# A change to a kernel

A Trainium2 kernel in raw Bass. Each change is traced through the code before it is run; then its result is given, and at the end why.

## The inputs

From the reference program:

~~~python
D_MODEL = 1024
BATCH = 1
SEQ = 256
DEPTH = 4
GRID_W = 64
CTX_LEN = 256
N_MIXERS = 3
D_FF = 4 * D_MODEL
RMS_EPS = 1e-6
ROPE_BASE = 10000.0
Q_BLOCK = 128
FOURIER_GROUPS = 4
DIFF_HEADS = D_MODEL // 128
DIFF_HEAD_DIM = D_MODEL // (2 * DIFF_HEADS)
DIFF_V_DIM = 2 * DIFF_HEAD_DIM
MLA_HEADS = 16
MLA_NOPE_DIM = 64
MLA_ROPE_DIM = 32
MLA_V_DIM = 64
MLA_Q_RANK = 256
MLA_KV_RANK = 128
MLA_DOWN = MLA_Q_RANK + MLA_KV_RANK + MLA_ROPE_DIM
N_FOURIER = (DEPTH + 2) // 3
N_DIFF = (DEPTH + 1) // 3
N_MLA = DEPTH // 3
DEPTH_2 = 1
N_META = 16
MIX_WIDTH = D_MODEL
POOL_WIDTH = MIX_WIDTH // 2
POOL_WINDOWS = (2, 4, 8, 16)
N_POOL_GROUPS = 4
POOL_GROUP = POOL_WIDTH // N_POOL_GROUPS
GLA_HEADS = 4
GLA_VDIM = MIX_WIDTH - POOL_WIDTH
GLA_HEAD_V = GLA_VDIM // GLA_HEADS
GLA_KDIM = GLA_VDIM // 2
GLA_HEAD_K = GLA_KDIM // GLA_HEADS
GATE_RANK = 16
GATE_NORMALIZER = 16.0
CHUNK = 64
N_GROUPS = 4
EXPERTS_PER_GROUP = 4
N_EXPERTS = N_GROUPS * EXPERTS_PER_GROUP
EPS = 1e-6
def setup_inputs(seed=0):
    out = dict(first_inputs(seed))
    for name, value in second_inputs(seed + 1).items():
        if name != "x":
            out[name + "_2"] = value
    return out
def setup_inputs(seed=0):
    import zlib
    import numpy as np
    out = dict(_drawn_inputs(seed))
    spreads = {}
    factors = {'diff_lambda_q1': 7.6,
     'diff_subln_g': 3.131,
     'mla_q_norm_g': 8.0,
     'mla_kv_norm_g': 8.0,
     'b_router_group_2': 21.829,
     'b_router_expert_2': 4.819}
    for name, (base, spread) in spreads.items():
        noise = np.random.default_rng([zlib.crc32(name.encode()), seed]).standard_normal(out[name].shape)
        drawn = base * np.exp(spread * noise) if base else spread * noise
        out[name] = __import__('jax').numpy.asarray(drawn.astype(out[name].dtype))
    for name, factor in factors.items():
        out[name] = (out[name] * factor).astype(out[name].dtype)
    return out
~~~

## The kernel

This version passes the check below. Parts that the changes do not touch are left out, as marked.

~~~python
from contextlib import ExitStack
import numpy as np
import concourse.bass as bass
from concourse import mybir
F32 = mybir.dt.float32
F32R = mybir.dt.float32r
ACT = mybir.ActivationFunctionType
ALU = mybir.AluOpType
AX = mybir.AxisListType
P = 128
D = 1024
KT = D // P
LAT = 256
CTX = 256
TOK = LAT + CTX
# ... lines 16 to 25 left out
HALF = 64
O_BATCH = 4
MLA_HEADS = 16
# ... lines 29 to 34 left out
RING = 4
RAW = 4
AHEAD = RING - 1
BANKS = 4
ATTENTION_BANKS = {"diff": (4, 5, 6, 7), "mla": (5, 6, 7)}
PANEL = KT * P
# ... lines 41 to 60 left out
        self.at = {}
# ... lines 62 to 64 left out
        self.at[name] = {"unit": len(self.units), "panel": len(self.panels), "tile": len(self.tiles), "aux": len(self.aux)}
# ... lines 66 to 76 left out
                    free = ("tile_done", len(self.tiles) + free + 1)
# ... lines 78 to 91 left out
    for turn in range(HEADS):
        h = turn - 1
        on = h >= 0
# ... lines 95 to 104 left out
    last = HEADS - 1
# ... lines 106 to 120 left out
    for turn in range(MLA_HEADS + 1):
# ... lines 122 to 137 left out
    for turn in range(MLA_HEADS - 1):
# ... lines 139 to 238 left out
def build_program(nc, a, out):
    ctx = ExitStack()
    sems = {}
    def s(name):
        if name not in sems:
            sems[name] = ctx.enter_context(nc.semaphore(name))
        return sems[name]
    with ctx:
        base = 16512
        at = {}
        def sb(name, shape, dtype=F32, over=None):
            nonlocal base
            size = int(np.prod(shape[1:])) * 4
            size = (size + 31) // 32 * 32
            if over is None:
                place, base = base, base + size
            else:
                place = over
            at[name] = place
            return nc.alloc_sbuf_tensor_at(name, list(shape), dtype, offset=place)
        X = sb("x", [P, KT, TOK])
        H_hi = sb("h_hi", [P, KT, TOK], F32R)
        H_lo = sb("h_lo", [P, KT, TOK], F32R)
# ... lines 262 to 264 left out
        W_hi = [sb(f"w_hi{r}", [P, PANEL], F32R) for r in range(RING)]
        W_lo = [sb(f"w_lo{r}", [P, PANEL], F32R) for r in range(RING)]
        w_raw = [sb(f"w_raw{r}", [P, KT, 2, P]) for r in range(RAW)]
        ident = sb("ident", [P, P])
        ones = sb("ones", [P, P])
# ... lines 270 to 283 left out
        norm_buf = [sb(f"norm{r}", [P, TOK]) for r in range(6)]
# ... lines 285 to 310 left out
        pt_hi, pt_lo = sb("pt_hi", [P, 6, LAT], F32R), sb("pt_lo", [P, 6, LAT], F32R)
# ... lines 312 to 320 left out
        rope32 = sb("rope32", [P, 2, LAT])
        kr_f = sb("kr_f", [P, TOK])
        ckv_f = sb("ckv_f", [P, TOK])
        kr_step = sb("kr_step", [P, TOK])
# ... lines 325 to 327 left out
        ckv_hi, ckv_lo = sb("ckv_hi", [P, TOK], F32R), sb("ckv_lo", [P, TOK], F32R)
        mq_f = sb("mq_f", [P, LAT])
        mq_hi, mq_lo = sb("mq_hi", [P, LAT], F32R), sb("mq_lo", [P, LAT], F32R)
        mk_hi = [sb(f"mk_hi{j}", [P, TOK], F32R) for j in range(2)]
# ... lines 332 to 338 stand in the diff
        assert base <= 229344, base
        base = work
# ... lines 341 to 398 left out
        psum = [ctx.enter_context(nc.psum_tensor(f"bank{b}", [P, 512], F32)) for b in range(8)]
        bank = psum[:BANKS]
# ... lines 401 to 403 left out
        sum_ps = psum[7]
# ... lines 405 to 594 left out
        def _(pool):
            pool.memset(ident[:, :], 0.0).then_inc(s("const"), 1)
            pool.memset(ones[:, :], 1.0).then_inc(s("const"), 1)
# ... lines 598 to 606 left out
            def swap_rotary(u, n):
# ... lines 608 to 615 left out
                        for b in range(2):
                            ins = pool.tensor_copy(y[:, :, :, b, :], x[:, :, :, 1 - b, :])
# ... lines 618 to 623 stand in the diff
                pool.affine_select(out=sc[:, 2 * i:2 * i + 2, :, :].rearrange("p h n c -> p (h n) c"),
                                   in_=sc[:, 2 * i:2 * i + 2, :, :].rearrange("p h n c -> p (h n) c"),
# ... lines 626 to 628 left out
        def _(act):
            def split_hi(n, i=None, tiles=0, raws=0):
                if isinstance(i, int):
                    n, i = n + i * MLP_TILES, None
                unit, place, _ = PLAN.panels[n]
                _, slot, value = PLAN.units[unit]
                act.wait_ge(s(f"raw_in{slot}"), later(value, i, raws))
                if n >= RING:
                    name, freed = PLAN.panels[n - RING][2]
                    act.wait_ge(s(name), later(freed, i, tiles))
                act.activation(W_hi[n % RING][:, :].rearrange("p (k c) -> p k c", c=P),
                               w_raw[slot][:, :, place, :], ACT.Copy).then_inc(s("w_hi"), 1)
            def square(name, n_cols, k, x_done=None):
# ... lines 642 to 648 left out
                act.activation(norm_buf[k % 2][:, c], X[:, k, c], ACT.Square).then_inc(s("sq"), 1)
# ... lines 650 to 701 left out
                        act.wait_ge(s("tile_done"), t + 1)
# ... lines 703 to 709 left out
                        act.wait_ge(s("tile_done"), t + 1)
# ... lines 711 to 728 left out
                            act.wait_ge(s("tile_done"), later(t0 + j + 1, b, MLP_TILES))
# ... lines 730 to 744 left out
            act.wait_ge(s("tile_done"), 1)
# ... lines 746 to 751 left out
                act.wait_ge(s("tile_done"), t0 + k + 1)
                act.activation(X[:, k, :], bank[(t0 + k) % BANKS][:, :], ACT.Copy).then_inc(s("x_cols"), 1)
            t0 = PLAN.at["vecs"]["tile"]
            act.wait_ge(s("tile_done"), t0 + 1)
# ... lines 756 to 773 left out
            def exps(h, tiles):
                def scaled(qt):
                    n = TOK if qt < 2 else CTX
                    act.wait_ge(s("z_mix"), 4 * h + qt + 1)
                    act.activation(p_raw[qt % 2][1][:, 0:n], p_raw[qt % 2][1][:, 0:n], ACT.Identity,
                                   scale=z_mix[:, 2 * qt + 1:2 * qt + 2]).then_inc(s("p_scaled"), 1)
                for qt in tiles:
                    n = TOK if qt < 2 else CTX
                    for j in range(2):
                        i = 2 * qt + j
                        act.wait_ge(s("neg_max"), 8 * h + i + 1)
                        if 4 * h + qt >= 2:
                            act.wait_ge(s("p_mix"), 4 * h + qt - 1)
                        _, ps = attention_tile("diff", "score", h, i)
                        act.activation(p_raw[qt % 2][j][:, 0:n], ps[:, 0:n], ACT.Exp,
                                       bias=neg_max[:, i:i + 1], accum_out=z[:, i:i + 1]).then_inc(s("p_exp"), 1)
                    if qt > tiles[0]:
                        scaled(qt - 1)
                scaled(tiles[-1])
            def diff_attention():
# ... lines 794 to 796 left out
                    act.wait_ge(s("tile_done"), t + 1)
# ... lines 798 to 802 left out
                def turn_weights(h):
                    for i in range(3):
                        done, ps = attention_tile("diff", "turn_p", h, i)
                        act.wait_ge(s("aux_done"), done)
                        act.activation(pt_hi[:, 2 * i:2 * i + 2, :].rearrange("p a b -> p (a b)"), ps[:, :],
                                       ACT.Copy).then_inc(s("pt_hi"), 1)
# ... lines 809 to 813 left out
                def head_output(h):
# ... lines 815 to 820 left out
                    act.activation(G_hi[:, h, :], o_g[:, :], ACT.Copy).then_inc(s("o_hi"), 1)
# ... lines 822 to 832 left out
                for turn in range(HEADS):
                    h = turn - 1
                    on = h >= 0
# ... lines 836 to 845 stand in the diff
                        turn_weights(h)
                    for j, (dst, src) in enumerate(((q_hi, q_f), (k_hi, k_f))):
                        act.wait_ge(s("roped"), 2 * turn + j + 1)
                        act.activation(dst[:, :], src[:, :], ACT.Copy).then_inc(s("qk_hi"), 1)
                    split_hi(p0 + 3 * turn + 2 + AHEAD)
                    if ready == 0:
                        output_roots(0, O_BATCH)
                    take(turn, 2, v_f)
                    if ready >= 0:
                        head_output(ready)
                    if on:
                        head_rows(h)
                    done, ps = attention_tile("diff", "turn_v", turn)
                    act.wait_ge(s("aux_done"), done)
# ... lines 860 to 867 stand in the diff
                for h in range(O_BATCH, last):
                    head_output(h)
# ... lines 870 to 877 left out
            def down_outputs():
                t0, p0 = PLAN.at["mlad"]["tile"], PLAN.at["mlad"]["panel"]
                ps = [bank[(t0 + j) % BANKS] for j in range(4)]
                split_hi(p0 + AHEAD)
                act.wait_ge(s("tile_done"), t0 + 1)
                act.activation(norm_buf[1][:, :], ps[0][:, :], ACT.Square).then_inc(s("down_sq"), 1)
                act.wait_ge(s("tile_done"), t0 + 2)
                act.activation(kr_f[:, :], ps[1][:, :], ACT.Copy).then_inc(s("kr_f"), 1)
# ... lines 886 to 891 stand in the diff
                    act.wait_ge(s("tile_done"), t0 + 3 + k)
# ... lines 893 to 907 stand in the diff
                    t = t0 + MLA_TILE_AT[what, i]
                    act.wait_ge(s("tile_done"), t + 1)
                    return bank[t % BANKS]
                def query(h):
                    act.wait_ge(s("mla_q"), h + 1)
                    act.activation(mq_hi[:, :], mq_f[:, :], ACT.Copy).then_inc(s("qk_hi"), 1)
                def keys(pair):
                    ps = made("k", pair)
                    for j in range(2):
                        half = slice(j * HALF, (j + 1) * HALF)
                        act.activation(mk_hi[j][half, :], ps[half, :], ACT.Copy).then_inc(s("mla_k_hi"), 1)
                def values(i):
                    ps = made("v", i)
                    act.activation(mv_hi[:, i % 4, 512 * (i // 4):512 * (i // 4 + 1)], ps[:, :], ACT.Copy).then_inc(s("v_hi"), 1)
# ... lines 922 to 924 left out
                for turn in range(MLA_HEADS + 2):
                    on = turn < MLA_HEADS
                    if on:
                        for i in range(2):
# ... lines 929 to 935 left out
                            act.activation(mp_raw[turn % 2][i][:, :], ps[:, :], ACT.Exp, bias=m_max[:, i:i + 1],
# ... lines 937 to 952 stand in the diff
                        act.wait_ge(s("z_inv"), BEFORE_MLA["z_inv"] + turn + 1)
                        act.activation(mp_raw[turn % 2][1][:, :], mp_raw[turn % 2][1][:, :], ACT.Identity,
                                       scale=m_zinv[:, turn % 2, 1:2]).then_inc(s("mla_norm1"), 1)
                    if turn >= 2:
                        h = turn - 2
                        half = slice((h % 2) * HALF, (h % 2 + 1) * HALF)
                        act.wait_ge(s("pv_done"), h + 1)
                        act.activation(G_hi[half, h // 2, 0:LAT], pv_ps[half, (h % 2) * LAT:(h % 2 + 1) * LAT],
                                       ACT.Copy).then_inc(s("o_hi"), 1)
                    for n in splits.get(turn, []):
                        if n == 4:
                            act.wait_ge(s("uq_swapped"), 2)
# ... lines 965 to 972 left out
            act.activation(dft_hi[:, :, :].rearrange("p k (a c) -> p (k a) c", a=2), dft_late, ACT.Copy).then_inc(s("dft_hi"), 1)
# ... lines 974 to 978 left out
            act.wait_ge(s("tile_done"), PLAN.at["meta"]["tile"] + 1)
# ... lines 980 to 1000 left out
                    act.wait_ge(s("tile_done"), t0 + i + 1)
# ... lines 1002 to 1127 left out
        def _(pe):
            def split_product(dst, w_hi, w_lo, r_hi, r_lo, start, stop):
                pe.matmul(dst, w_hi, r_hi, start=start, stop=False)
                pe.matmul(dst, w_hi, r_lo, start=False, stop=False)
                return pe.matmul(dst, w_lo, r_hi, start=False, stop=stop)
            def wait_bank(t, i=None, step=KT):
                if t >= BANKS:
                    name, value = PLAN.tiles[t - BANKS]
                    pe.wait_ge(s(name), later(value, i, step))
            def panel_product(n, t, r_hi, r_lo, c, i=None, ready=None, rows=P):
                if isinstance(i, int):
                    n, t, i = n + i * MLP_TILES, t + i * MLP_TILES, None
                pe.wait_ge(s("panel_ready"), later(n + 1, i, MLP_TILES))
                wait_bank(t, i)
                dst = bank[t % BANKS][0:rows, 0:c.stop - c.start]
                for k in range(KT):
                    if ready:
                        ready(k)
                    w = slice(k * P, k * P + rows)
                    ins = split_product(dst, W_hi[n % RING][:, w], W_lo[n % RING][:, w], r_hi[:, k, c],
                                        r_lo[:, k, c], k == 0, k == KT - 1)
                ins.then_inc(s("tile_done"), 1)
# ... lines 1150 to 1162 left out
                            ins.then_inc(s("tile_done"), 1)
# ... lines 1164 to 1195 left out
            def fourier(name, streams, norm_name):
# ... lines 1197 to 1203 left out
                            pe.wait_ge(s("tile_done"), t - tt - (n_tok + 2))
# ... lines 1205 to 1209 left out
                        ins.then_inc(s("tile_done"), 1)
# ... lines 1211 to 1226 left out
                        ins.then_inc(s("tile_done"), 1)
# ... lines 1228 to 1230 left out
                for m in range(KT):
                    n = PLAN.at[name]["panel"] + m
                    panel_product(n, t + m, H_hi, H_lo, slice(0, streams * LAT),
                                  ready=lambda k: pe.wait_ge(s("four_lo"), f0 + (n_tok + 2) * (k // 2) + n_tok + k % 2 + 1))
            def mlp(layer, n_cols):
# ... lines 1236 to 1238 left out
                ready = h_ready(f"mlp{layer}")
# ... lines 1240 to 1268 left out
                         ident[0:VEC_COUNT[0], 0:VEC_COUNT[0]]).then_inc(s("tile_done"), 1)
# ... lines 1270 to 1280 left out
                ins.then_inc(s("tile_done"), 1)
# ... lines 1282 to 1289 left out
            ins.then_inc(s("tile_done"), 1)
# ... lines 1291 to 1293 left out
            pe.matmul(bank[(t0 + 1) % BANKS][:, 0:2], ones[0:1, :], lam_row[:, 0:2], start=True, stop=True).then_inc(s("tile_done"), 1)
# ... lines 1295 to 1308 left out
            def diff_attention():
                t0, p0 = PLAN.at["diff"]["tile"], PLAN.at["diff"]["panel"]
                full = slice(0, TOK)
                def scores(h, tiles):
                    for qt in tiles:
                        dst = [take_aux("diff", "score", h, 2 * qt + j) for j in range(2)]
                        keys = full if qt < 2 else slice(LAT, TOK)
                        n = keys.stop - keys.start
                        q = slice(qt * P, (qt + 1) * P)
                        for r, (lhs, rhs) in enumerate(((q_hi, k_hi), (q_hi, k_lo), (q_lo, k_hi))):
                            for j in range(2):
                                half = slice(j * HALF, (j + 1) * HALF)
# ... lines 1321 to 1326 stand in the diff
                        dst = take_aux("diff", "turn_p", h, i)
                        for j in range(2):
                            for q in range(2):
                                key = q * TOK + (2 * i + j) * P if i < 2 else 2 * TOK + q * CTX + j * P
                                ins = pe.transpose(dst[:, j * LAT + q * P:j * LAT + (q + 1) * P],
                                                   p_all[:, key:key + P], ident[:, :])
                        ins.then_inc(s("aux_done"), 1)
# ... lines 1334 to 1340 left out
                def weighted_values(h):
                    dst = take_aux("diff", "pv", h)
                    pe.wait_ge(s("v_lo"), h + 1)
                    pe.wait_ge(s("pt_lo"), 3 * h + 3)
                    for tt in range(4):
                        q = slice(tt % 2 * P, (tt % 2 + 1) * P)
                        keys = [(kt, kt) for kt in range(4)] if tt < 2 else [(4, 2), (5, 3)]
                        for i, (kp, kv) in enumerate(keys):
                            ins = split_product(dst[:, tt * P:(tt + 1) * P], pt_hi[:, kp, q], pt_lo[:, kp, q],
                                                v_hi[:, kv, :], v_lo[:, kv, :], i == 0, i == len(keys) - 1)
                    ins.then_inc(s("aux_done"), 1)
                for turn in range(HEADS):
                    h = turn - 1
# ... lines 1354 to 1368 stand in the diff
                        weighted_values(h)
                    dst = take_aux("diff", "turn_v", turn)
# ... lines 1371 to 1375 left out
                def out_products(h):
                    pe.wait_ge(s("o_lo"), h + 1)
                    w = slice(h * P, (h + 1) * P)
                    for m in range(3):
                        if h == 0:
                            pe.wait_ge(s("panel_ready"), po + m + 1)
                            wait_bank(to + m)
                        r = (po + m) % RING
                        ins = split_product(bank[(to + m) % BANKS][:, :], W_hi[r][:, w], W_lo[r][:, w], G_hi[:, h, :],
                                            G_lo[:, h, :], h == 0, h == HEADS - 1)
                        if h == HEADS - 1:
# ... lines 1387 to 1396 stand in the diff
                for h in range(O_BATCH, last):
                    turn_output(h)
                weighted_values(last)
                for h in range(O_BATCH, last):
                    out_products(h)
                turn_output(last)
                out_products(last)
                for m in range(3, KT):
                    panel_product(po + m, to + m, G_hi, G_lo, full)
            norm_sum("mix1", TOK)
            diff_attention()
            mlp(1, TOK)
# ... lines 1409 to 1417 stand in the diff
                for k in range(2):
                    ins = pe.matmul(pv_ps[:, 0:LAT], ones[:, :], norm_buf[0][:, k * LAT:(k + 1) * LAT], start=(k == 0), stop=(k == 1))
                ins.then_inc(s("down_sum"), 1)
            def mla_attention():
                t0, p0 = PLAN.at["mla"]["tile"], PLAN.at["mla"]["panel"]
                po, to = PLAN.at["mlao"]["panel"], PLAN.at["mlao"]["tile"]
                def begin(n, what, i):
                    t = t0 + MLA_TILE_AT[what, i]
                    pe.wait_ge(s("panel_ready"), p0 + n + 1)
# ... lines 1427 to 1429 left out
                def query(h):
                    dst, hi, lo = begin([0, 2, 4, 5][h // 4], "q", h)
# ... lines 1432 to 1435 left out
                    ins.then_inc(s("tile_done"), 1)
                def keys(pair):
                    dst, hi, lo = begin([1, 3][pair // 4], "k", pair)
                    pe.wait_ge(s("ckv_lo"), 1)
                    w = slice((pair % 4) * P, (pair % 4 + 1) * P)
                    split_product(dst[:, :], hi[:, w], lo[:, w], ckv_hi[:, :], ckv_lo[:, :], True, True).then_inc(s("tile_done"), 1)
                def values(i):
                    dst, hi, lo = begin([1, 3][i // 4], "v", i)
                    pe.wait_ge(s("ckv_lo"), 1)
                    tok = slice((i % 4) * P, (i % 4 + 1) * P)
                    split_product(dst[:, :], ckv_hi[:, tok], ckv_lo[:, tok], hi[:, 4 * P:8 * P], lo[:, 4 * P:8 * P],
# ... lines 1447 to 1453 stand in the diff
                        q = slice(i * P, (i + 1) * P)
                        split_product(dst[:, :], mq_hi[:, q], mq_lo[:, q], mk_hi[h % 2][:, :], mk_lo[h % 2][:, :],
                                      True, True).then_inc(s("aux_done"), 1)
                def turn_weights(h):
                    pe.wait_ge(s("mla_norm0"), h + 1)
                    pe.wait_ge(s("mla_norm1"), h + 1)
                    for i in range(2):
                        dst = take_aux("mla", "turn_p", h, i)
                        for j in range(2):
                            for q in range(2):
                                ins = pe.transpose(dst[:, j * LAT + q * P:j * LAT + (q + 1) * P],
                                                   mp_raw[h % 2][q][:, (2 * i + j) * P:(2 * i + j + 1) * P], ident[:, :])
                        ins.then_inc(s("aux_done"), 1)
                def weighted_values(h):
# ... lines 1468 to 1470 left out
                    pe.wait_ge(s("pt_lo"), BEFORE_MLA["pt_lo"] + 2 * h + 2)
# ... lines 1472 to 1478 stand in the diff
                    w = slice(pair * P, (pair + 1) * P)
                    for m in range(3):
                        if pair == 0:
                            pe.wait_ge(s("panel_ready"), po + m + 1)
                            wait_bank(to + m)
                        r = (po + m) % RING
                        ins = split_product(bank[(to + m) % BANKS][:, 0:LAT], W_hi[r][:, w], W_lo[r][:, w], G_hi[:, pair, 0:LAT],
# ... lines 1486 to 1504 stand in the diff
                for pair in range(4):
                    out_products(pair)
                turn_weights(MLA_HEADS - 1)
                for pair in range(4, 7):
                    out_products(pair)
# ... lines 1510 to 1527 left out
            ins.then_inc(s("tile_done"), 1)
# ... lines 1529 to 1564 left out
            def mixer_rest():
# ... lines 1566 to 1583 left out
                for i in range(2):
                    ps = mix_tile("state", i)
                    for n in range(4):
                        for j in range(2):
                            half = slice(j * HALF, (j + 1) * HALF)
                            h = 2 * i + j
                            keys = k_rows_m[:, i, half] if n == 0 else k_rows[:, i, n - 1, half]
# ... lines 1591 to 1634 left out
            def expert_in(x, n, what, i=None, ready=None):
# ... lines 1636 to 1640 left out
                for j in range(2):
                    hi, lo = expert_panel(n + j, i)
# ... lines 1643 to 1658 left out
            def expert_out(x, n, i=None):
                pe.wait_ge(s("e_lo"), later(x + 1, i, EXPERT_TURNS))
                for j in range(2):
                    hi, lo = expert_panel(n + j, i)
# ... lines 1663 to 1711 left out
        def _(dve):
# ... lines 1713 to 1718 left out
            def split_lo_at(n, i=None):
                if isinstance(i, int):
                    n, i = n + i * MLP_TILES, None
                dve.wait_ge(s("w_hi"), later(n + 1, i, MLP_TILES))
                split_lo(n)
# ... lines 1724 to 1736 left out
            def apply(name, n_cols, pairs):
                ni, c = NORM_AT[name], slice(0, n_cols)
                dve.wait_ge(s("rstd"), ni + 1)
                def lo(k):
# ... lines 1741 to 1794 left out
                dve.wait_ge(s("tile_done"), later(t + 1, i, MLP_TILES))
# ... lines 1796 to 1847 left out
            def mlp(layer, streams, next_norm):
# ... lines 1849 to 1853 left out
                def lo(j, b):
# ... lines 1855 to 1917 left out
            dve.wait_ge(s("tile_done"), PLAN.at["vecs"]["tile"] + 2)
# ... lines 1919 to 1932 left out
            def mixes(h, tiles):
# ... lines 1934 to 1956 left out
            def diff_attention():
# ... lines 1958 to 1973 left out
                def turned_lo(h, i):
                    _, ps = attention_tile("diff", "turn_p", h, i)
                    dve.wait_ge(s("pt_hi"), 3 * h + i + 1)
                    dve.tensor_tensor(pt_lo[:, 2 * i:2 * i + 2, :].rearrange("p a b -> p (a b)"), ps[:, :],
                                      pt_hi[:, 2 * i:2 * i + 2, :].rearrange("p a b -> p (a b)").bitcast(F32),
                                      ALU.subtract).then_inc(s("pt_lo"), 1)
# ... lines 1980 to 1984 left out
                def output_lo(h):
                    dve.wait_ge(s("o_hi"), h + 1)
                    dve.tensor_tensor(G_lo[:, h, :], o_g[:, :], G_hi[:, h, :].bitcast(F32),
                                      ALU.subtract).then_inc(s("o_lo"), 1)
                for turn in range(HEADS):
                    h = turn - 1
                    on = h >= 0
# ... lines 1992 to 1999 stand in the diff
                    if on:
                        for i in range(3):
                            turned_lo(h, i)
                    for j, (lo, hi, f) in enumerate(((q_lo, q_hi, q_f), (k_lo, k_hi, k_f))):
                        dve.wait_ge(s("qk_hi"), 2 * turn + j + 1)
                        dve.tensor_tensor(lo[:, :], f[:, :], hi[:, :].bitcast(F32), ALU.subtract).then_inc(s("qk_lo"), 1)
# ... lines 2006 to 2010 left out
                    if ready >= 0:
                        output_lo(ready)
                    _, ps = attention_tile("diff", "turn_v", turn)
                    dve.wait_ge(s("v_hi"), turn + 1)
                    dve.tensor_tensor(v_lo[:, :, :].rearrange("p a b -> p (a b)"), ps[:, :],
# ... lines 2016 to 2023 stand in the diff
                    scale_output(O_BATCH + i)
                    turned_lo(last, i)
                for h in range(O_BATCH, last):
# ... lines 2027 to 2039 left out
            dve.wait_ge(s("rope_in"), 16)
# ... lines 2041 to 2044 left out
            def down_outputs():
# ... lines 2046 to 2051 stand in the diff
                dve.scalar_tensor_tensor(ckv_f[:, :], ps[0][:, :], vcol("mla_kv_norm_g"), norm_buf[3][:, :], ALU.mult,
                                         ALU.mult).then_inc(s("ckv_t"), 1)
                split_lo_at(p0 + 1 + AHEAD)
                for k in range(2):
                    dve.wait_ge(s("cq_hi"), k + 1)
# ... lines 2057 to 2084 stand in the diff
                t0, p0 = PLAN.at["mla"]["tile"], PLAN.at["mla"]["panel"]
                def made(what, i):
                    return bank[(t0 + MLA_TILE_AT[what, i]) % BANKS]
                def query(h):
                    dve.wait_ge(s("tile_done"), t0 + MLA_TILE_AT["q", h] + 1)
# ... lines 2090 to 2092 left out
                def query_lo(h):
                    dve.wait_ge(s("qk_hi"), BEFORE_MLA["qk_hi"] + h + 1)
                    dve.tensor_tensor(mq_lo[:, :], mq_f[:, :], mq_hi[:, :].bitcast(F32), ALU.subtract).then_inc(s("qk_lo"), 1)
                def keys(pair):
                    ps = made("k", pair)
                    for j in range(2):
                        half = slice(j * HALF, (j + 1) * HALF)
                        dve.wait_ge(s("mla_k_hi"), 2 * pair + j + 1)
                        dve.tensor_tensor(mk_lo[j][half, :], ps[half, :], mk_hi[j][half, :].bitcast(F32),
                                          ALU.subtract).then_inc(s("mla_k_lo"), 1)
                def values(i):
                    c = slice(512 * (i // 4), 512 * (i // 4 + 1))
                    dve.wait_ge(s("v_hi"), BEFORE_MLA["v_hi"] + i + 1)
                    dve.tensor_tensor(mv_lo[:, i % 4, c], made("v", i)[:, :], mv_hi[:, i % 4, c].bitcast(F32),
                                      ALU.subtract).then_inc(s("v_lo"), 1)
# ... lines 2108 to 2111 left out
                for turn in range(MLA_HEADS + 2):
# ... lines 2113 to 2123 left out
                    if on:
# ... lines 2125 to 2129 left out
                        dve.wait_ge(s("z_inv"), BEFORE_MLA["z_inv"] + turn + 1)
                        dve.tensor_scalar(mp_raw[turn % 2][0][:, :], mp_raw[turn % 2][0][:, :], m_zinv[:, turn % 2, 0:1],
# ... lines 2132 to 2146 stand in the diff
                        h = turn - 2
                        half = slice((h % 2) * HALF, (h % 2 + 1) * HALF)
                        dve.wait_ge(s("o_hi"), BEFORE_MLA["o_hi"] + h + 1)
                        dve.tensor_tensor(G_lo[half, h // 2, 0:LAT], pv_ps[half, (h % 2) * LAT:(h % 2 + 1) * LAT],
                                          G_hi[half, h // 2, 0:LAT].bitcast(F32), ALU.subtract).then_inc(s("o_lo"), 1)
# ... lines 2152 to 2160 left out
            dve.tensor_tensor(dft_lo[:, :, :].rearrange("p k (a c) -> p (k a) c", a=2), dft_late,
                              dft_hi[:, :, :].bitcast(F32).rearrange("p k (a c) -> p (k a) c", a=2), ALU.subtract).then_inc(s("dft_lo"), 1)
# ... lines 2163 to 2210 left out
            def pooling():
# ... lines 2212 to 2214 left out
                for g, dst in enumerate((win_a, win_b, win_a, win_b)):
                    lo = 2 * width - 1
# ... lines 2217 to 2263 left out
                dve.wait_ge(s("tile_done"), t + 1)
# ... lines 2265 to 2378 left out
        turn = where[f // (2 * n_freq)] * inv_freq[f % n_freq][:, None]
        sign = np.where(f // n_freq % 2 == 0, -1.0, 1.0)[:, None]
        both = np.stack([np.cos(turn), np.sin(turn) * sign], axis=1)
        return np.tile(both, (reps, 1, 1)).astype(np.float32)
    turn = rope(ROPE, 1).transpose(1, 0, 2).reshape(2 * ROPE, LAT)
# ... lines 2384 to 2398 left out
~~~

## The check

Each version is built for the chip and then run in the instruction-level simulator with its race detector on. The run must end, and the outputs must be finite and agree with the reference within bounds. A version can fail by a data race, a semaphore race, a deadlock, NaN or inf, wrong values, a read of memory that it has not written, or a refusal by the build. The simulator fills memory that was never written with NaN and refuses most reads of bytes that still belong to an earlier tile. The race detector takes semaphore waits and drains, with what follows from them, as order. Queue order serves between TensorE's matmuls and transposes, except in the row-tile case below; on another engine it does not order a compute instruction's write after an earlier compute instruction's read, whatever the distance. It also counts as data races, when nothing orders them, two engines on one PSUM bank and 32-partition quadrant, reads included; two matmuls from different row tiles of one tiling mode into one bank and quadrant; and two Pool instructions in which different Q7 cores both read or both write the same 16 partitions, the cores being counted from each operand's start partition. A wait on an engine's compute instruction covers its earlier compute instructions. Most reads of SBUF or PSUM bytes last written under another tensor's name are refused, padding included.

## Change 1, to the kernel above

~~~diff
--- before.py
+++ after.py
@@ -332,7 +332,8 @@
         mk_lo = [sb(f"mk_lo{j}", [P, TOK], F32R) for j in range(2)]
         mv_hi = H_hi[:, :, :].rearrange("p (t a) c -> p t (a c)", t=4)
         mv_lo = H_lo[:, :, :].rearrange("p (t a) c -> p t (a c)", t=4)
-        mpt_hi, mpt_lo = sb("mpt_hi", [P, 4, LAT], F32R), sb("mpt_lo", [P, 4, LAT], F32R)
+        mpt_hi = [sb("mpt_hi0", [P, 4, LAT], F32R), sb("mpt_hi1", [P, 4, LAT], F32R, over=at["norm0"])]
+        mpt_lo = [sb("mpt_lo0", [P, 4, LAT], F32R), sb("mpt_lo1", [P, 4, LAT], F32R, over=at["norm2"])]
         m_max = sb("m_max", [P, 2])
         m_z = sb("m_z", [P, 2])
         m_zinv = sb("m_zinv", [P, 2, 2])
@@ -618,6 +619,13 @@
                 ins.then_inc(s("uq_swapped"), 1)
             u = PLAN.at["mla"]["unit"]
             swap_rotary(u, 0)
+            pool.wait_ge(s("kr_hi"), 1)
+            pool.wait_ge(s("uq_swapped"), 1)
+            pool.tensor_tensor(mk_lo[0][HALF:P, :], kr_f[HALF:P, :], mk_hi[0][HALF:P, :].bitcast(F32),
+                               ALU.subtract).then_inc(s("kr_lo"), 1)
+            pool.tensor_tensor(mk_lo[1][0:HALF, :], kr_f[0:HALF, :], mk_hi[1][0:HALF, :].bitcast(F32),
+                               ALU.subtract).then_inc(s("kr_lo"), 1)
+            pool.wait_ge(s("kr_lo"), 2)
             swap_rotary(u + 2, 1)
             for i in range(2):
                 pool.wait_ge(s("sc_in"), i + 1)
@@ -836,10 +844,10 @@
                     ready = h - O_BATCH
                     split_hi(p0 + 3 * turn + AHEAD)
                     if on:
-                        exps(h, (0, 1))
+                        exps(h, (0,))
                     take(turn, 0, q_f, HALF ** -0.5)
                     if on:
-                        exps(h, (2, 3))
+                        exps(h, (1, 2, 3))
                     split_hi(p0 + 3 * turn + 1 + AHEAD)
                     take(turn, 1, k_f)
                     if on:
@@ -860,8 +868,7 @@
                     act.activation(v_hi[:, :, :].rearrange("p a b -> p (a b)"), ps[:, :],
                                    ACT.Copy).then_inc(s("v_hi"), 1)
                 last = HEADS - 1
-                exps(last, (0, 1))
-                exps(last, (2, 3))
+                exps(last, range(4))
                 head_output(O_BATCH - 1)
                 output_roots(O_BATCH, last - O_BATCH)
                 turn_weights(last)
@@ -886,6 +893,9 @@
                 act.wait_ge(s("down_sum"), 1)
                 act.activation(norm_buf[3][:, :], sum_ps[:, :], ACT.Sqrt, bias=eps[:, 0:1],
                                scale=1.0 / KV_RANK).then_inc(s("down_root"), 1)
+                act.wait_ge(s("kr_turned"), 3)
+                act.activation(mk_hi[0][HALF:P, :], kr_f[HALF:P, :], ACT.Copy)
+                act.activation(mk_hi[1][0:HALF, :], kr_f[0:HALF, :], ACT.Copy).then_inc(s("kr_hi"), 1)
                 act.wait_ge(s("uq_swapped"), 1)
                 split_hi(p0 + 1 + AHEAD)
                 for k in range(2):
@@ -893,15 +903,12 @@
                     act.activation(cq_hi[:, k, :], ps[2 + k][:, 0:LAT], ACT.Identity,
                                    scale=vcol("mla_q_norm_g", k)).then_inc(s("cq_hi"), 1)
                     act.activation(norm_buf[0][:, k * LAT:(k + 1) * LAT], ps[2 + k][:, 0:LAT], ACT.Square).then_inc(s("down_sq"), 1)
-                split_hi(p0 + 2 + AHEAD)
                 act.wait_ge(s("ckv_t"), 1)
                 act.activation(ckv_hi[:, :], ckv_f[:, :], ACT.Copy).then_inc(s("ckv_hi"), 1)
-                act.wait_ge(s("kr_turned"), 3)
-                act.activation(mk_hi[0][HALF:P, :], kr_f[HALF:P, :], ACT.Copy)
-                act.activation(mk_hi[1][0:HALF, :], kr_f[0:HALF, :], ACT.Copy).then_inc(s("kr_hi"), 1)
                 act.wait_ge(s("down_sum"), 2)
                 act.activation(norm_buf[2][:, 0:LAT], pv_ps[:, 0:LAT], ACT.Sqrt, bias=eps[:, 0:1],
                                scale=1.0 / Q_RANK).then_inc(s("down_root"), 1)
+                split_hi(p0 + 2 + AHEAD)
             def mla_attention():
                 t0, p0 = PLAN.at["mla"]["tile"], PLAN.at["mla"]["panel"]
                 def made(what, i):
@@ -937,16 +944,16 @@
                                            accum_out=m_z[:, i:i + 1]).then_inc(s("p_exp"), 1)
                     if turn + 1 < MLA_HEADS:
                         query(turn + 1)
+                    if turn % 2 and turn + 1 < MLA_HEADS:
+                        keys((turn + 1) // 2)
                     if 1 <= turn <= MLA_HEADS:
                         for i in range(2):
                             done, ps = attention_tile("mla", "turn_p", turn - 1, i)
                             act.wait_ge(s("aux_done"), done)
-                            if turn >= 2:
-                                act.wait_ge(s("pv_done"), turn - 1)
-                            act.activation(mpt_hi[:, 2 * i:2 * i + 2, :].rearrange("p a b -> p (a b)"), ps[:, :],
+                            if turn >= 3:
+                                act.wait_ge(s("pv_done"), turn - 2)
+                            act.activation(mpt_hi[(turn - 1) % 2][:, 2 * i:2 * i + 2, :].rearrange("p a b -> p (a b)"), ps[:, :],
                                            ACT.Copy).then_inc(s("pt_hi"), 1)
-                    if turn % 2 and turn + 1 < MLA_HEADS:
-                        keys((turn + 1) // 2)
                     for i in VALUE_TILES.get(turn, []):
                         values(i)
                     if on:
@@ -1321,6 +1328,16 @@
                                 ins = pe.matmul(dst[j][:, 0:n], lhs[half, q], rhs[half, keys], start=(r == 0), stop=(r == 2))
                                 if r == 2:
                                     ins.then_inc(s("aux_done"), 1)
+                def panel_part(n, t, ks):
+                    if ks[0] == 0:
+                        pe.wait_ge(s("panel_ready"), n + 1)
+                        wait_bank(t)
+                    for k in ks:
+                        w = slice(k * P, (k + 1) * P)
+                        ins = split_product(bank[t % BANKS][:, :], W_hi[n % RING][:, w], W_lo[n % RING][:, w], H_hi[:, k, :],
+                                            H_lo[:, k, :], k == 0, k == KT - 1)
+                    if ks[-1] == KT - 1:
+                        ins.then_inc(s("tile_done"), 1)
                 def turn_weights(h):
                     pe.wait_ge(s("p_mix"), 4 * h + 4)
                     for i in range(3):
@@ -1354,15 +1371,20 @@
                     on = h >= 0
                     ready = h - O_BATCH
                     if on:
+                        n, t = p0 + 3 * turn, t0 + 3 * turn
                         pe.wait_ge(s("qk_lo"), 2 * h + 2)
-                        scores(h, range(2))
-                        panel_product(p0 + 3 * turn, t0 + 3 * turn, H_hi, H_lo, full)
-                        scores(h, range(2, 4))
-                        panel_product(p0 + 3 * turn + 1, t0 + 3 * turn + 1, H_hi, H_lo, full)
+                        scores(h, [0])
+                        panel_product(n, t, H_hi, H_lo, full)
+                        scores(h, [1, 2])
+                        panel_part(n + 1, t + 1, range(4))
+                        scores(h, [3])
+                        panel_part(n + 1, t + 1, range(4, KT))
+                        panel_part(n + 2, t + 2, range(4))
                         turn_weights(h)
+                        panel_part(n + 2, t + 2, range(4, KT))
                     else:
                         first_products([p0, p0 + 1], t0, H_hi, H_lo, full, h_ready("mix1"))
-                    panel_product(p0 + 3 * turn + 2, t0 + 3 * turn + 2, H_hi, H_lo, full)
+                        panel_product(p0 + 2, t0 + 2, H_hi, H_lo, full)
                     if ready >= 0:
                         turn_output(ready)
                     if on:
@@ -1387,10 +1409,12 @@
                             ins.then_inc(s("tile_done"), 1)
                 last = HEADS - 1
                 pe.wait_ge(s("qk_lo"), 2 * last + 2)
-                scores(last, range(2))
-                scores(last, range(2, 4))
-                for h in range(O_BATCH - 1):
-                    out_products(h)
+                scores(last, [0, 1])
+                out_products(0)
+                scores(last, [2])
+                out_products(1)
+                scores(last, [3])
+                out_products(2)
                 turn_output(O_BATCH - 1)
                 turn_weights(last)
                 out_products(O_BATCH - 1)
@@ -1409,9 +1433,11 @@
             def down_products():
                 t0, p0 = PLAN.at["mlad"]["tile"], PLAN.at["mlad"]["panel"]
                 first_products([p0, p0 + 1], t0, H_hi, H_lo, slice(0, TOK), h_ready("mix2"))
-                panel_product(p0 + 2, t0 + 2, H_hi, H_lo, slice(0, LAT))
-                pe.wait_ge(s("down_sq"), 1)
-                pe.matmul(sum_ps[:, :], ones[:, :], norm_buf[1][:, :], start=True, stop=True).then_inc(s("down_sum"), 1)
+                def key_sum(k):
+                    if k == KT // 2:
+                        pe.wait_ge(s("down_sq"), 1)
+                        pe.matmul(sum_ps[:, :], ones[:, :], norm_buf[1][:, :], start=True, stop=True).then_inc(s("down_sum"), 1)
+                panel_product(p0 + 2, t0 + 2, H_hi, H_lo, slice(0, LAT), ready=key_sum)
                 panel_product(p0 + 3, t0 + 3, H_hi, H_lo, slice(0, LAT))
             def query_sum():
                 pe.wait_ge(s("down_sq"), 3)
@@ -1447,7 +1473,7 @@
                                   True, True).then_inc(s("tile_done"), 1)
                 def scores(h):
                     pe.wait_ge(s("qk_lo"), BEFORE_MLA["qk_lo"] + h + 1)
-                    pe.wait_ge(s("kr_lo"), 1)
+                    pe.wait_ge(s("kr_lo"), 2)
                     pe.wait_ge(s("mla_k_lo"), h + 1)
                     for i in range(2):
                         dst = take_aux("mla", "score", h, i)
@@ -1472,7 +1498,7 @@
                     pair = slice((h // 2) * P, (h // 2 + 1) * P)
                     for kt in range(4):
                         ins = split_product(pv_ps[:, (h % 2) * LAT:(h % 2 + 1) * LAT], mv_hi[:, kt, pair], mv_lo[:, kt, pair],
-                                            mpt_hi[:, kt, :], mpt_lo[:, kt, :], kt == 0, kt == 3)
+                                            mpt_hi[h % 2][:, kt, :], mpt_lo[h % 2][:, kt, :], kt == 0, kt == 3)
                     ins.then_inc(s("pv_done"), 1)
                 def out_products(pair):
                     pe.wait_ge(s("o_lo"), BEFORE_MLA["o_lo"] + 2 * pair + 2)
@@ -1486,19 +1512,19 @@
                                             G_lo[:, pair, 0:LAT], pair == 0, pair == KT - 1)
                         if pair == KT - 1:
                             ins.then_inc(s("tile_done"), 1)
+                query_sum()
                 query(0)
-                query_sum()
                 keys(0)
                 for turn in range(MLA_HEADS):
                     scores(turn)
+                    if turn:
+                        turn_weights(turn - 1)
                     if turn + 1 < MLA_HEADS:
                         query(turn + 1)
+                    if turn % 2 and turn + 1 < MLA_HEADS:
+                        keys((turn + 1) // 2)
                     if turn >= 2:
                         weighted_values(turn - 2)
-                    if turn:
-                        turn_weights(turn - 1)
-                    if turn % 2 and turn + 1 < MLA_HEADS:
-                        keys((turn + 1) // 2)
                     for i in VALUE_TILES.get(turn, []):
                         values(i)
                 weighted_values(MLA_HEADS - 2)
@@ -1992,8 +2018,8 @@
                     ready = h - O_BATCH
                     split_lo_at(p0 + 3 * turn + AHEAD)
                     if on:
-                        mixes(h, (0, 1))
-                        mixes(h, (2, 3))
+                        mixes(h, (0,))
+                        mixes(h, (1, 2, 3))
                     rotate_latents(turn, 0, q_f)
                     split_lo_at(p0 + 3 * turn + 1 + AHEAD)
                     rotate_latents(turn, 1, k_f)
@@ -2016,8 +2042,7 @@
                                       v_hi[:, :, :].rearrange("p a b -> p (a b)").bitcast(F32),
                                       ALU.subtract).then_inc(s("v_lo"), 1)
                 last = HEADS - 1
-                mixes(last, (0, 1))
-                mixes(last, (2, 3))
+                mixes(last, range(4))
                 output_lo(O_BATCH - 1)
                 invert_outputs(O_BATCH, last - O_BATCH, 1)
                 for i in range(last - O_BATCH):
@@ -2046,6 +2071,15 @@
                 t0, p0 = PLAN.at["mlad"]["tile"], PLAN.at["mlad"]["panel"]
                 ps = [bank[(t0 + j) % BANKS] for j in range(4)]
                 split_lo_at(p0 + AHEAD)
+                dve.wait_ge(s("rope_in"), 48)
+                dve.wait_ge(s("kr_f"), 1)
+                kr_swapped, kr_straight, keys = kr_step[:, 0:LAT], kr_step[:, LAT:TOK], kr_f[:, 0:LAT]
+                dve.stream_shuffle(kr_swapped, keys, swap8).then_inc(s("kr_turned"), 1)
+                dve.tensor_tensor(kr_straight, keys, rope32[:, 0, :], ALU.mult)
+                dve.wait_ge(s("kr_turned"), 1)
+                dve.tensor_tensor(kr_swapped, kr_swapped, rope32[:, 1, :], ALU.mult).then_inc(s("kr_turned"), 1)
+                dve.wait_ge(s("kr_turned"), 2)
+                dve.tensor_tensor(keys, kr_straight, kr_swapped, ALU.add).then_inc(s("kr_turned"), 1)
                 dve.wait_ge(s("down_root"), 1)
                 dve.reciprocal(norm_buf[3][:, :], norm_buf[3][:, :]).then_inc(s("down_inv"), 1)
                 dve.wait_ge(s("down_inv"), 1)
@@ -2057,28 +2091,15 @@
                     dve.wait_ge(s("down_sq"), k + 2)
                     dve.scalar_tensor_tensor(cq_lo[:, k, :], ps[2 + k][:, 0:LAT], vcol("mla_q_norm_g", k),
                                              cq_hi[:, k, :].bitcast(F32), ALU.mult, ALU.subtract).then_inc(s("cq_lo"), 1)
-                dve.wait_ge(s("ckv_hi"), 1)
-                dve.tensor_tensor(ckv_lo[:, :], ckv_f[:, :], ckv_hi[:, :].bitcast(F32), ALU.subtract).then_inc(s("ckv_lo"), 1)
-                split_lo_at(p0 + 2 + AHEAD)
-                dve.wait_ge(s("rope_in"), 48)
-                dve.wait_ge(s("kr_f"), 1)
-                kr_swapped, kr_straight, keys = kr_step[:, 0:LAT], kr_step[:, LAT:TOK], kr_f[:, 0:LAT]
-                dve.stream_shuffle(kr_swapped, keys, swap8).then_inc(s("kr_turned"), 1)
-                dve.tensor_tensor(kr_straight, keys, rope32[:, 0, :], ALU.mult)
-                dve.wait_ge(s("kr_turned"), 1)
-                dve.tensor_tensor(kr_swapped, kr_swapped, rope32[:, 1, :], ALU.mult).then_inc(s("kr_turned"), 1)
-                dve.wait_ge(s("kr_turned"), 2)
-                dve.tensor_tensor(keys, kr_straight, kr_swapped, ALU.add).then_inc(s("kr_turned"), 1)
-                dve.wait_ge(s("kr_hi"), 1)
-                dve.tensor_tensor(mk_lo[0][HALF:P, :], kr_f[HALF:P, :], mk_hi[0][HALF:P, :].bitcast(F32), ALU.subtract)
-                dve.tensor_tensor(mk_lo[1][0:HALF, :], kr_f[0:HALF, :], mk_hi[1][0:HALF, :].bitcast(F32),
-                                  ALU.subtract).then_inc(s("kr_lo"), 1)
                 dve.wait_ge(s("down_root"), 2)
                 dve.reciprocal(norm_buf[2][:, 0:LAT], norm_buf[2][:, 0:LAT]).then_inc(s("down_inv"), 1)
                 dve.wait_ge(s("down_inv"), 2)
                 for j in range(2):
                     ins = dve.tensor_tensor(q_table[:, j, :], q_table[:, j, :], norm_buf[2][:, 0:LAT], ALU.mult)
                 ins.then_inc(s("q_table"), 1)
+                dve.wait_ge(s("ckv_hi"), 1)
+                dve.tensor_tensor(ckv_lo[:, :], ckv_f[:, :], ckv_hi[:, :].bitcast(F32), ALU.subtract).then_inc(s("ckv_lo"), 1)
+                split_lo_at(p0 + 2 + AHEAD)
                 dve.wait_ge(s("q_table"), 1)
             swap8 = [i ^ 8 for i in range(32)]
             def mla_attention():
@@ -2132,15 +2153,15 @@
                                           None, ALU.mult).then_inc(s("mla_norm0"), 1)
                     if turn + 1 < MLA_HEADS:
                         query_lo(turn + 1)
+                    if turn % 2 and turn + 1 < MLA_HEADS:
+                        keys((turn + 1) // 2)
                     if 1 <= turn <= MLA_HEADS:
                         for i in range(2):
                             _, ps = attention_tile("mla", "turn_p", turn - 1, i)
                             dve.wait_ge(s("pt_hi"), BEFORE_MLA["pt_hi"] + 2 * (turn - 1) + i + 1)
-                            dve.tensor_tensor(mpt_lo[:, 2 * i:2 * i + 2, :].rearrange("p a b -> p (a b)"), ps[:, :],
-                                              mpt_hi[:, 2 * i:2 * i + 2, :].rearrange("p a b -> p (a b)").bitcast(F32),
-                                              ALU.subtract).then_inc(s("pt_lo"), 1)
-                    if turn % 2 and turn + 1 < MLA_HEADS:
-                        keys((turn + 1) // 2)
+                            hi = mpt_hi[(turn - 1) % 2][:, 2 * i:2 * i + 2, :].rearrange("p a b -> p (a b)")
+                            lo = mpt_lo[(turn - 1) % 2][:, 2 * i:2 * i + 2, :].rearrange("p a b -> p (a b)")
+                            dve.tensor_tensor(lo, ps[:, :], hi.bitcast(F32), ALU.subtract).then_inc(s("pt_lo"), 1)
                     for i in VALUE_TILES.get(turn, []):
                         values(i)
                     if turn >= 2:
~~~

### Trace

1. Hunks in order.
- SBUF: `mpt_hi`/`mpt_lo` become lists. Copy 1 lies over `norm0` and `norm2`.
- Pool: two `tensor_tensor` into `mk_lo` halves, `kr_lo` +2, waits on `kr_hi`, `uq_swapped`, `kr_lo`.
- ACT diff: `exps` grouped (0), (1,2,3), then range(4) for the last head.
- ACT down: `mk_hi` copies earlier, `split_hi(p0 + 2 + AHEAD)` last.
- ACT MLA: `keys` before the turned weights; `pv_done` wait is `turn - 2` from turn 3.
- PE diff: `panel_part`, scores interleaved with panels; the tail interleaves `out_products`.
- PE down: key sum inside panel p0+2 at k=4. PE MLA: `kr_lo` 2, `mpt[h % 2]`, `query_sum` first, `turn_weights` and `keys` before `weighted_values`.
- DVE: `mixes` grouped likewise; rotary key block moved up; `ckv_lo` and its split moved down; MLA `keys` earlier.

2. Overlay size. `[P, 4, LAT]` takes 4096 bytes per partition. Each `norm_buf` takes 512*4 = 2048, and six are allocated consecutively. `mpt_hi[1]` covers norm0 and norm1, `mpt_lo[1]` covers norm2 and norm3. Named allocation stays at 8192 bytes for the pair, so `assert base <= 229344` sees no growth.

3. Could `mpt_hi[1]` overwrite live squares? ACT first writes it at turn 2, for head 1. PE reads norm1 in the key sum and norm0 in `query_sum`; ACT has waited `down_sum` 1 and 2. For `mpt_lo[1]`, DVE reads norm3 in the `ckv_t` instruction and norm2 in the `q_table` multiplies. Queue order would not protect a later DVE write, but `dve.wait_ge(s("q_table"), 1)` covers both reads.

4. Reuse distance. At turn 3 ACT writes copy 0 for head 2 and waits `pv_done` 1, which is head 0. At turn 8 it writes copy 1 for head 7 and waits 6, covering head 5. At turn 16 it writes head 15 and waits 14, covering head 13. Each is the previous user of that copy. DVE writes lo after `pt_hi`, which follows that wait. Both copies are filled in two halves before PE waits `pt_lo` 2h+2, so PE reads them under the right name.

5. After MLA, can norm buffers be rewritten too early? Head 15 uses copy 1. ACT waits `pv_done` 16 before its `o_hi`, DVE waits that `o_hi`, and output pair 7 needs the resulting `o_lo`. Whether omitted query lines use norm0..norm3 as scratch is not visible.

6. Pool operands. All are SBUF, which Pool may access. Instruction one starts every operand at partition 64, so cores 0-3 take 64..127; a full-width swap would use cores 4-7 there. `pool.wait_ge(s("uq_swapped"), 1)` finishes the earlier swap and what preceded it; `pool.wait_ge(s("kr_lo"), 2)` finishes both before the next. The two subtracts touch disjoint partitions. The Trainium skill's GPSIMD page demands a semaphore wait when different cores follow each other on written partitions, and these waits supply it.

7. Data for those subtracts: `kr_hi` follows two ACT copies, which follow `kr_turned` 3. The wait covers the first copy too. DVE later writes only the opposite halves of `mk_lo`. PE waits `kr_lo` 2, reachable only after both increments.

8. Does the Pool wait form a cycle? ACT posts `kr_hi` before waiting `uq_swapped` 1. Pool needs only the first swap and `kr_hi`. ACT needs `kr_turned` 3; DVE gives it after `split_lo_at(p0 + AHEAD)`, `rope_in` 48 and `kr_f` 1, before `down_root`. ACT's split precedes `kr_f`. No cycle shows. The DMA that raises `rope_in` to 48 stands in omitted lines; were it queued behind a raw slot that a later split frees, the earlier wait would matter.

9. Does moving the rotary block lose order on `kr_step` or `kr_f`? The block keeps its internal waits at 1 and 2. `kr_f` 1 follows tile t0+2, whose product consumed DVE's final H_lo, so earlier DVE accesses are complete before it begins.

10. Down sum: at k=4 of tile t0+2, PE waits `down_sq` 1, posted after tile t0+1. The sum goes to bank 7 with its own start; the panel group is in one of banks 0-3, so its written bits survive. `query_sum` needs three `down_sq`, all before ACT waits `down_sum` 2. DVE gets `down_root` 2, then `ckv_lo`, then the split of p0+5. Of the panels, `query(0)` needs only p0+4, already split. `keys(0)` waits for p0+5. No cycle.

11. Diff, turn 1: PE does score qt0 in two banks, panel n, then qt1 and qt2. qt2 needs qt0's banks, freed by `exps(h, (0,))`. ACT then takes tile t, already complete, and runs qt1. qt3 needs qt1's `p_exp`; PE has only half a panel between. Panel n+1 finishes before `turn_weights`, so `take(turn, 1, k_f)` passes. Panel n+2 was split in the previous turn, and its bank belonged to tile t-2, also taken.

12. Are the groups of three safe? ACT does qt1, qt2, scaled 1, then qt3 waiting `p_mix` 4h+2, which is qt1. Thus scaling precedes the demand. The body of `mixes` is omitted; `exps` is written for any contiguous tile list, though that does not prove `mixes` is. Score order and count are unchanged, hence aux numbering too.

13. `panel_part`: start only at k=0, stop and `tile_done` at k=7. Interleaved scores and transposes use banks 4-7. Ring slots n+1 and n+2 are released by `tile_done` only at completion. Tail: `out_products(0..2)` needs outputs 0..2, finished by turn 7, and banks of tiles 20, 21, 22, all taken before the final `exps`.

14. MLA order at turn 3: scores(3), turned 2, query 4, keys pair 2, values weighted for head 1. Aux order stays score, turn. The second turned tile needs the bank of score 0 of turn 3, freed by `p_exp`, ACT's first work. `mla_norm1` for head 2 ends ACT's turn 2, needing nothing from PE's turn 3. DVE's maximum is assumed visible before its query wait; those lines are omitted. Main tile order query, keys, values is unchanged.

15. Keys early at turn 3: ACT overwrites `mk_hi[1]`, read by scores(3). ACT's exponentials of both score tiles precede, so PE is finished. DVE's `mk_lo` write follows `mla_k_hi` and is ordered likewise.

16. Weighing: no certain fault is found. The riskiest access is the second weight copy over norm0..norm3, closed by ACT's `down_sum` 2 and DVE's `q_table` 1. Remaining risk is in the unseen `mixes`, the `rope_in` queue and the query scratch. The forecast is a pass.

Verdict before the run: it passes the check (chance of passing: 80 in 100).

### Result

The version passed the check. It also gave the right result on a Trainium2 chip.

## Why change 1 passed

A near version failed with a data race:

~~~text
RaceCondition: Serialization hazard (Pool instruction with Q7 core 4 reading SBUF partitions 64-79 then Pool instruction with Q7 core 0 reading SBUF partitions 64-79): the earlier instruction is Pool instruction #21 and engine Pool is only synchronized with Pool instructions through #13 when the current instruction issues; two Q7 cores both reading, or both writing, the same 16 SBUF partitions at the same time can corrupt data and hang the Pool engine (seen on trn2 hardware). Make the Pool engine wait for the earlier instruction's completion before it issues the current one.
Earlier instruction:
[cut]
~~~

From that version to this one:

~~~diff
--- before.py
+++ after.py
@@ -621,7 +621,10 @@
             swap_rotary(u, 0)
             pool.wait_ge(s("kr_hi"), 1)
-            pool.tensor_tensor(mk_lo[0][HALF:P, :], kr_f[HALF:P, :], mk_hi[0][HALF:P, :].bitcast(F32), ALU.subtract)
+            pool.wait_ge(s("uq_swapped"), 1)
+            pool.tensor_tensor(mk_lo[0][HALF:P, :], kr_f[HALF:P, :], mk_hi[0][HALF:P, :].bitcast(F32),
+                               ALU.subtract).then_inc(s("kr_lo"), 1)
             pool.tensor_tensor(mk_lo[1][0:HALF, :], kr_f[0:HALF, :], mk_hi[1][0:HALF, :].bitcast(F32),
                                ALU.subtract).then_inc(s("kr_lo"), 1)
+            pool.wait_ge(s("kr_lo"), 2)
             swap_rotary(u + 2, 1)
             for i in range(2):
@@ -1471,5 +1474,5 @@
                 def scores(h):
                     pe.wait_ge(s("qk_lo"), BEFORE_MLA["qk_lo"] + h + 1)
-                    pe.wait_ge(s("kr_lo"), 1)
+                    pe.wait_ge(s("kr_lo"), 2)
                     pe.wait_ge(s("mla_k_lo"), h + 1)
                     for i in range(2):
~~~

The riskiest new code is the pair of Pool subtracts after `swap_rotary(u, 0)`. The first has operands starting at partition 64, so Q7 core 0 works on 64-79. In an instruction starting at partition 0, core 4 has those partitions. Pool order does not hold the cores together, as the GPSIMD page also says.

The near version waited only for `kr_hi`, an ACT increment that says nothing about Pool's own copies. Its message reports core 4 and then core 0 reading 64-79, with Pool synchronised only through #13 and the earlier instruction being #21. The later one fits the first subtract, the Pool instruction shown there whose operands start at partition 64. The added `pool.wait_ge(s("uq_swapped"), 1)` waits for the swap before it, and with it the fault is gone.

In the opposite direction, `pool.wait_ge(s("kr_lo"), 2)` completes both subtracts before `swap_rotary(u + 2, 1)`; the version with only the first wait was not run. The subtracts use cores 0-3 on 64-127 and then on 0-63, so they share no partitions. PE's threshold of 2 matches the two increments.

The deciding rule is the message's: two Q7 cores must not both read, or both write, the same 16 partitions without a completion wait. Before the change these subtracts ran on DVE, where it does not arise.

The other new reuse, weight copies over `norm0` to `norm3`, is held by `down_sum` 2, the `q_table` wait and `pv_done` at `turn - 2`.

The trace in hindsight. The forecast was right. Step 6 decided it: it counts cores from partition 64, names cores 4-7 for a full-width swap there, and closes both sides with the `uq_swapped` and `kr_lo` waits. It rests this on written partitions, while the message concerns two reads; the same waits cover both. Steps 3 and 4 close the overlay with the right heads: 0, 5 and 13. No argument fails, but three details are loose. Step 9's "tile t0+2" and step 10's "tile t0+1" are `tile_done` counts, so the tiles meant are t0+1 and t0 in the numbering that step 10 uses for the panel. In step 14 `mla_norm1` does not end ACT's turn 2: the `o_hi` copy and any splits follow it. Steps 5, 8, 12 and 14 leaned on omitted lines: norm scratch use, the `rope_in` queue, the body of `mixes` and the DVE maximum. The pass settles these doubts for the simulated run, and the chip run gave the right result.

To carry over. When an elementwise instruction starting at partition 64 moves onto Pool between full-width Pool instructions, count the Q7 cores from each operand's start. Then look for a wait on Pool's own completion on both sides, for shared reads as well as writes.
